# A change to a kernel

A Trainium2 kernel in Tile. Each change is traced through the code before it is run; then its result is given, and at the end why.

## The inputs

From the reference program:

~~~python
D_MODEL = 1024
BATCH = 1
SEQ = 512
DEPTH = 2
HEAD_DIM = 64
N_MIX_HEADS = D_MODEL // HEAD_DIM
A_Q_HEADS = N_MIX_HEADS // 2
A_KV_HEADS = 2
B_Q_HEADS = N_MIX_HEADS - A_Q_HEADS
B_KV_HEADS = 2
MIX_WIDTH = (A_Q_HEADS + B_Q_HEADS) * HEAD_DIM
QA_W = A_Q_HEADS * HEAD_DIM
KVA_W = A_KV_HEADS * HEAD_DIM
QB_W = B_Q_HEADS * HEAD_DIM
KVB_W = B_KV_HEADS * HEAD_DIM
IN_WIDTH = QA_W + 2 * KVA_W + QB_W + 2 * KVB_W
SPLITS = [QA_W, QA_W + KVA_W, QA_W + 2 * KVA_W, QA_W + 2 * KVA_W + QB_W,
          QA_W + 2 * KVA_W + QB_W + KVB_W]
BLOCK = 128
WINDOW = 128
GRID_W = 64
ROPE_THETA = 10000.0
ROPE_FREQS = HEAD_DIM // 4
PEER_HEADS = 8
PEER_NKEYS = 128
PEER_EXPERTS = PEER_NKEYS * PEER_NKEYS
PEER_DKEY = 256
PEER_TOPK = 16
PEER_CHUNK = 128
DEEPNORM_ALPHA = (2.0 * DEPTH) ** 0.25
DEEPNORM_BETA = (8.0 * DEPTH) ** -0.25
LN_EPS = 1e-5
RMS_EPS = 1e-6
NEG_INF = -1e30
kernel_name = 'hymba_axial_window_peer_encoder'
_drawn_inputs = setup_inputs
def setup_inputs(seed: int = 0) -> dict:
    key = jax.random.key(seed)
    ks = jax.random.split(key, 24)
    L, D = DEPTH, D_MODEL
    beta = DEEPNORM_BETA
    def nrm(k, shape, std):
        return jax.random.normal(k, shape, jnp.float32) * std
    x = nrm(ks[0], (BATCH, SEQ, D), 1.0)
    ln_in_g = 1.0 + nrm(ks[1], (D,), 0.02)
    ln_in_b = nrm(ks[2], (D,), 0.02)
    col_scale = jnp.concatenate([
        jnp.ones((QA_W + KVA_W,), jnp.float32), jnp.full((KVA_W,), beta, jnp.float32),
        jnp.ones((QB_W + KVB_W,), jnp.float32), jnp.full((KVB_W,), beta, jnp.float32)])
    w_in = nrm(ks[3], (L, D, IN_WIDTH), D ** -0.5) * col_scale
    qn_g = 1.0 + nrm(ks[4], (L, HEAD_DIM), 0.02)
    kn_g = 1.0 + nrm(ks[5], (L, HEAD_DIM), 0.02)
    sink = nrm(ks[6], (L, B_Q_HEADS), 0.5)
    gn_a_g = 1.0 + nrm(ks[7], (L, QA_W), 0.02)
    gn_b_g = 1.0 + nrm(ks[8], (L, QB_W), 0.02)
    w_o = nrm(ks[9], (L, MIX_WIDTH, D), beta * MIX_WIDTH ** -0.5)
    ln1_g = 1.0 + nrm(ks[10], (L, D), 0.02)
    ln1_b = nrm(ks[11], (L, D), 0.02)
    peer_wq = nrm(ks[12], (L, D, PEER_HEADS * PEER_DKEY), D ** -0.5)
    peer_keys = nrm(ks[13], (L, PEER_HEADS, 2, PEER_NKEYS, PEER_DKEY // 2), (PEER_DKEY // 2) ** -0.5)
    peer_u = nrm(ks[14], (L, PEER_EXPERTS, D), D ** -0.5)
    peer_v = nrm(ks[15], (L, PEER_EXPERTS, D), beta * (PEER_HEADS * PEER_TOPK) ** -0.5)
    ln2_g = 1.0 + nrm(ks[16], (L, D), 0.02)
    ln2_b = nrm(ks[17], (L, D), 0.02)
    return {'x': x, 'ln_in_g': ln_in_g, 'ln_in_b': ln_in_b, 'w_in': w_in,
            'qn_g': qn_g, 'kn_g': kn_g, 'sink': sink, 'gn_a_g': gn_a_g, 'gn_b_g': gn_b_g,
            'w_o': w_o, 'ln1_g': ln1_g, 'ln1_b': ln1_b, 'peer_wq': peer_wq,
            'peer_keys': peer_keys, 'peer_u': peer_u, 'peer_v': peer_v,
            'ln2_g': ln2_g, 'ln2_b': ln2_b}
def setup_inputs(seed=0):
    import zlib
    import numpy as np
    out = dict(_drawn_inputs(seed))
    spreads = {}
    factors = {'qn_g': 8.0,
     'kn_g': 8.0,
     'sink': 8.0,
     'gn_a_g': 6.721,
     'gn_b_g': 8.0,
     'peer_wq': 2.685,
     'peer_keys': 2.678,
     'peer_u': 2.948,
     'peer_v': 2.681}
    for name, (base, spread) in spreads.items():
        noise = np.random.default_rng([zlib.crc32(name.encode()), seed]).standard_normal(out[name].shape)
        drawn = base * np.exp(spread * noise) if base else spread * noise
        out[name] = __import__('jax').numpy.asarray(drawn.astype(out[name].dtype))
    for name, factor in factors.items():
        out[name] = (out[name] * factor).astype(out[name].dtype)
    return out
~~~

## The kernel

This version passes the check below. Parts that the changes do not touch are left out, as marked.

~~~python
import math
from contextlib import ExitStack
import concourse.bass as bass
import concourse.tile as tile
from concourse import mybir
from concourse._compat import with_exitstack
F32 = mybir.dt.float32
F32R = mybir.dt.float32r
F16 = mybir.dt.float16
BF16 = mybir.dt.bfloat16
I32 = mybir.dt.int32
U32 = mybir.dt.uint32
AF = mybir.ActivationFunctionType
ALU = mybir.AluOpType
AX = mybir.AxisListType
P = 128
D = 1024
KD = D // P
S = 512
NC = S // P
L = 2
HD = 64
NE = 16384
NB = 128
PH = 8
TK = 16
J = PH * TK
LN_EPS = 1e-5
RMS_EPS = 1e-6
ALPHA = (2.0 * L) ** 0.25
NEG = -1e30
GS = 2.0 ** 15
TG = 32
NX = 32
GB = 4
LEAD = 24
REST = 3
AHEAD = 1
PAD = 8
NTAIL = 6
NCAND = [TK // (a + 1) for a in range(TK)]
COFF = [sum(NCAND[:a]) for a in range(TK)]
NCD = sum(NCAND)
@with_exitstack
def encoder_kernel(ctx: ExitStack, tc: tile.TileContext, x, ln_in_g, ln_in_b, w_in, qn_g, kn_g, sink,
                   gn_a_g, gn_b_g, w_o, ln1_g, ln1_b, peer_wq, peer_keys, peer_ut, peer_u, peer_v,
                   ln2_g, ln2_b, ident_c, cos_c, sin_c, dist_c, iota4_c, look_c, out):
    nc = tc.nc
    v, act, pe, pool = nc.vector, nc.scalar, nc.tensor, nc.gpsimd
    MUL, ADD, SUB, MAX, EQ = ALU.mult, ALU.add, ALU.subtract, ALU.max, ALU.is_equal
    gat = [0]
    dense = [1, 2, 3]
    T0 = dense[0] * P
    ND = len(dense) * P
    NA = ND - NX
    NQ = P // NX
    NTG = ND // TG
    cp = ctx.enter_context(tc.tile_pool(name="cp", bufs=1))
    sm = ctx.enter_context(tc.tile_pool(name="sm", bufs=2))
    ws = ctx.enter_context(tc.tile_pool(name="ws", bufs=4))
    dr = ctx.enter_context(tc.tile_pool(name="dr", bufs=1, space=bass.MemoryType.DRAM))
    ps = ctx.enter_context(tc.tile_pool(name="ps", bufs=1, space=bass.MemoryType.PSUM))
    def sbuf(name, bufs=1, side="left"):
        return tc.alloc_tile_pool(name=name, bufs=bufs, side=side, reuse_waits="tile")
    def acc_bank(nm):
        return ps.tile([P, 512], F32, tag="acc", name=nm, bufs=6)
    def mm_bank(nm):
        return ps.tile([P, 512], F32, tag="mm", name=nm, bufs=2)
    def bc(ap, shape):
        return ap.to_broadcast(shape)
    h = cp.tile([P, NC, D], F32, name="h")
    i1f = cp.tile([P, NC, J], F16, name="i1f")
    i2f = cp.tile([P, NC, J], F16, name="i2f")
    gte = cp.tile([P, NC, J], F32, name="gte")
    def rsqrt(src, scale, eps, n, nm):
        a = sm.tile([P, 16], F32, tag="rs_a", name=nm + "a")[:, :n]
        y = sm.tile([P, 16], F32, tag="rs_y", name=nm + "y", bufs=4)[:, :n]
        t = sm.tile([P, 16], F32, tag="rs_t", name=nm + "t")[:, :n]
        v.tensor_scalar(a, src, float(scale), float(eps), op0=MUL, op1=ADD)
        v.tensor_scalar(y.bitcast(I32), a.bitcast(I32), -0.5, 1597463007.0, op0=MUL, op1=ADD)
        for _ in range(3):
            v.scalar_tensor_tensor(t, y, -0.5, y, op0=MUL, op1=MUL)
            v.tensor_tensor(out=t, in0=t, in1=a, op=MUL)
            v.scalar_tensor_tensor(y, t, 1.5, y, op0=ADD, op1=MUL)
        return y
    def bload(src, n, tag):
        t = sm.tile([P, n], F32, tag=tag, name=tag, bufs=1)
        nc.sync.dma_start(t, src[None, :].to_broadcast([P, n]))
        return t
    def moments(st):
        mv = sm.tile([P, 2], F32, tag="ln_mv", name="ln_mv")
        v.bn_aggr(out=mv, in_=st.rearrange("p a b -> p (a b)"))
        return mv[:, 0:1], rsqrt(mv[:, 1:2], 1.0, LN_EPS, 1, "lnr")
    def norm_steps(c, g_t, b_t):
        hc = h[:, c, :]
        st = sm.tile([P, 2, 6], F32, tag="ln_st", name="ln_st")
        for i in range(2):
            v.bn_stats(out=st[:, i, :], in_=hc[:, i * 512:(i + 1) * 512])
        yield
        mean, r = moments(st)
        yield
        v.scalar_tensor_tensor(hc, hc, mean, g_t, op0=SUB, op1=MUL)
        yield
        v.scalar_tensor_tensor(hc, hc, r, b_t, op0=MUL, op1=ADD)
    def layer_norm(c, g_t, b_t):
        for _ in norm_steps(c, g_t, b_t):
            pass
    def transpose_rows(src, dst, nm, lo=None, gain=None, halves=(0, 1)):
        for q in halves:
            qs = slice(q * 4, (q + 1) * 4)
            b = acc_bank(nm)
            for i in range(4):
                k = q * 4 + i
                pe.transpose(b[:, i * P:(i + 1) * P], src[:, k * P:(k + 1) * P], ident)
            bv = b.rearrange("p (k t) -> p k t", k=4)
            if gain is not None:
                v.tensor_tensor(out=dst[:, qs, :], in0=bv, in1=bc(gain[:, qs, None], [P, 4, P]), op=MUL)
            else:
                act.copy(dst[:, qs, :], bv)
            if lo is not None:
                v.tensor_tensor(out=lo[:, qs, :], in0=bv, in1=dst[:, qs, :].bitcast(F32), op=SUB)
    def norm_group(cs, g_t, b_t):
        n = len(cs)
        mv = sm.tile([P, NC, 2], F32, tag="ln_mg", name="ln_mg", bufs=1)
        for i, c in enumerate(cs):
            st = sm.tile([P, 2, 6], F32, tag="ln_st", name="ln_st")
# ... lines 127 to 134 left out
    def load_w(src, nm):
        t = ws.tile([P, 2048], F32, tag="wst", name=nm)
        nc.sync.dma_start(t, src)
        return t
    def load_x(c):
        nc.sync.dma_start(h[:, c, :], x[c * P:(c + 1) * P, :])
    load_x(0)
    g_in = bload(ln_in_g, D, "ln_g")
    b_in = bload(ln_in_b, D, "ln_b")
    ident = cp.tile([P, P], F32, name="ident")
    nc.sync.dma_start(ident, ident_c)
    load_x(1)
    w_first = [load_w(w_in[0, 0], "w_k")]
# ... lines 148 to 150 left out
    def first_norm(c):
        hc = h[:, c, :]
        jk = ws.tile([P, 2048], F32, tag="wst", name="sq")[:, :D]
        s1 = sm.tile([P, 2], F32, tag="fn_s", name="fn_s")
        mean = sm.tile([P, 2], F32, tag="fn_m", name="fn_m")
        act.activation(jk, hc, AF.Copy, accum_out=s1[:, 0:1])
        v.tensor_scalar(mean[:, 0:1], s1[:, 0:1], -1.0 / D, None, op0=MUL)
        v.tensor_scalar(mean[:, 1:2], s1[:, 0:1], 1.0 / D, None, op0=MUL)
        act.activation(jk, hc, AF.Square, bias=mean[:, 0:1], accum_out=s1[:, 1:2])
        r = rsqrt(s1[:, 1:2], 1.0 / D, LN_EPS, 1, "fnr")
        v.scalar_tensor_tensor(hc, hc, mean[:, 1:2], g_in, op0=SUB, op1=MUL)
        v.scalar_tensor_tensor(hc, hc, r, b_in, op0=MUL, op1=ADD)
    layer_norm(0, g_in, b_in)
    iota4 = ws.tile([P, 2048], F32, tag="wst", name="iota4").bitcast(F16)[:, :P * 4]
    nc.sync.dma_start(iota4, iota4_c)
    iota2 = cp.tile([P, P, 2], F16, name="iota2")
    v.tensor_copy(iota2, iota4.rearrange("p (n t) -> p n t", t=4)[:, :, 0:2])
    sel = cp.tile([P, P], F32, name="sel")
    v.tensor_scalar(sel, ident, 0.0, None, op0=MUL)
    for q in range(NQ):
        v.tensor_tensor(out=sel[:, P - NX:], in0=sel[:, P - NX:], in1=ident[:, q * NX:(q + 1) * NX], op=ADD)
    look = cp.tile([P, 3, TK, 8], F16, name="look")
    nc.sync.dma_start(look.rearrange("p a k j -> p (a k j)"), look_c)
    cos = cp.tile([P, NC, HD], F32, name="cos")
    sin = cp.tile([P, NC, HD], F32, name="sin")
    dist = cp.tile([P, 384], BF16, name="dist")
# ... lines 177 to 179 left out
    for l in range(L):
# ... lines 181 to 188 left out
        gn = sm.tile([P, KD], F32, tag="gn", name="gn", bufs=1)
# ... lines 190 to 192 left out
        def rotary_tables(g_t):
            for fn, src in (("c", cos), ("s", sin)):
                t = pj.tile([P, NC, HD], F32, tag="tab" + fn, name="tab" + fn, bufs=1)
                pool.tensor_tensor(out=t, in0=src, in1=bc(g_t[:, None, :], [P, NC, HD]), op=MUL)
                tabs[fn] = t
        def norm_keys(kr, ms):
            nr = pj.tile([P, 3, 8, HD], F32, tag="nr", name="nr", bufs=1)
            xn, t2 = (nr[:, i].rearrange("p (c n) d -> p c n d", c=NC) for i in (1, 2))
            s4 = [P, NC, 2, HD]
            r = rsqrt(ms.rearrange("p c n -> p (c n)"), 1.0 / HD, RMS_EPS, NC * 2, "nk").rearrange("p (c n) -> p c n", n=2)
            v.tensor_tensor(out=xn, in0=kr[:, :, 0:2, :], in1=bc(r[:, :, :, None], s4), op=MUL)
            v.tensor_tensor(out=t2, in0=xn, in1=bc(tabs["s"][:, :, None, :], s4), op=MUL)
            v.tensor_tensor(out=xn, in0=xn, in1=bc(tabs["c"][:, :, None, :], s4), op=MUL)
            for c in range(NC):
                xr, tr, dr_ = (t[:, c, 0:2, :].rearrange("p n (a f) -> p (n a) f", a=2) for t in (xn, t2, kr))
                v.tensor_tensor(out=dr_[:, :, :16], in0=xr[:, :, :16], in1=tr[:, :, 16:], op=ADD)
                v.tensor_tensor(out=dr_[:, :, 16:], in0=xr[:, :, 16:], in1=tr[:, :, :16], op=ADD)
        def norm_rope(src, n, c, dst):
            nr = pj.tile([P, 3, 8, HD], F32, tag="nr", name="nr", bufs=1)
            sq, xn, t2 = (nr[:, i, :n, :] for i in range(3))
            ms = sm.tile([P, 8], F32, tag="nr_ms", name="nr_ms")[:, :n]
# ... lines 214 to 224 left out
        vN = ac.tile([P, NC, 256], F32, name="vN")
        khh = ac.tile([P, 4, S], F32R, name="khh")
        kll = ac.tile([P, 4, S], F32R, name="kll")
        qall = ac.tile([P, NC, D], F32, tag="q", name="q")
        order = dense + gat
        pj = sbuf(f"pj{l}", bufs=2)
        hTh = pj.tile([P, KD, S], F32R, name="hTh", bufs=1)
        hTl = xq.tile([P, 2 * KD * ND + PAD], F32R, tag="x", name="hTl")[:, :KD * S].rearrange("p (k t) -> p k t", k=KD)
        def load_split(src, nm, w=None):
            w = load_w(src, nm) if w is None else w
            r = []
            for i in range(2):
                x_ = w[:, i * D:(i + 1) * D]
                hi = pj.tile([P, 4, 256], F32R, tag="whi", name="whi", bufs=4)
                lo = pj.tile([P, 4, 256], F32R, tag="wlo", name="wlo", bufs=4)
                act.copy(hi.rearrange("p k n -> p (k n)"), x_)
                v.tensor_tensor(out=lo.rearrange("p k n -> p (k n)"), in0=x_,
                                in1=hi.rearrange("p k n -> p (k n)").bitcast(F32), op=SUB)
                r.append((hi, lo))
            return r
        def proj(c, w, nm):
            b = acc_bank(nm)
            cs = slice(c * P, (c + 1) * P)
            for k in range(KD):
                hi, lo = w[k // 4]
                pe.matmul(b[:, :256], hTh[:, k, cs], hi[:, k % 4, :], start=k == 0, stop=False)
                pe.matmul(b[:, :256], hTh[:, k, cs], lo[:, k % 4, :], start=False, stop=False)
                pe.matmul(b[:, :256], hTl[:, k, cs], hi[:, k % 4, :], start=False, stop=k == KD - 1)
            return b
        rotary_tables(gk)
        kr = pj.tile([P, NC, 4, HD], F32, tag="kr", name="kr", bufs=1)
        kms = sm.tile([P, NC, 2], F32, tag="k_ms", name="k_ms", bufs=1)
        wk = wv = None
        for c in gat + dense:
            cs = slice(c * P, (c + 1) * P)
            transpose_rows(h[:, c, :], hTh[:, :, cs], f"tr_h{c}", lo=hTl[:, :, cs])
            if c == gat[0]:
                wk = load_split(w_in[l, 0], "w_k", w_first[0] if l == 0 else None)
            if l == 0 and c != dense[-1]:
                first_norm(c + 1)
            if c == gat[0]:
                wv = load_split(w_in[l, 1], "w_v", w_first[1] if l == 0 else None)
            b = proj(c, wk, "ps_k")
            act.copy(kr[:, c].rearrange("p a d -> p (a d)"), b[:, :256])
            sq = pj.tile([P, 3, 8, HD], F32, tag="nr", name="nr", bufs=1)[:, 0, :2, :]
# ... lines 270 to 274 left out
        def flip_k(c):
            kh = pj.tile([P, 4, 2, HD], F32R, tag="kh", name="kh", bufs=1)
            kl = pj.tile([P, 4, 2, HD], F32R, tag="kl", name="kl", bufs=1)
            kx = bc(kr[:, c, :, None, :], [P, 4, 2, HD])
            act.copy(kh, kx)
            v.tensor_tensor(out=kl, in0=kx, in1=kh.bitcast(F32), op=SUB)
            for src, dst in ((kh, khh), (kl, kll)):
                b = acc_bank("ps_kt")
                for i in range(4):
                    pe.transpose(b[:, i * P:(i + 1) * P], src[:, i].rearrange("p a d -> p (a d)").bitcast(F32), ident)
                act.copy(dst[:, :, c * P:(c + 1) * P], b.rearrange("p (a t) -> p a t", a=4))
        rotary_tables(gq)
# ... lines 287 to 307 left out
        def begin(c, part):
            if part == 0:
                st[c] = dict(qT=at_.tile([P, 16, P], F32R, tag="qT", name="qT", bufs=2),
                             den=sm.tile([P, 16], F32, tag="den", name="den"),
                             ms=sm.tile([P, 16], F32, tag="oms", name="oms"),
                             o=ao.tile([P, 16, HD], F32, tag="o", name="o", bufs=2),
                             m8=sm.tile([P, 8], F32, tag="m8", name="m8"))
            q2 = at_.tile([P, 4, 2, HD], F32R, tag="q2", name="q2", bufs=4)
            x_ = qall[:, c, part * 256:(part + 1) * 256].rearrange("p (n d) -> p n d", n=4)
            act.copy(q2[:, :, 0, :], x_)
            v.tensor_tensor(out=q2[:, :, 1, :], in0=x_, in1=q2[:, :, 0, :].bitcast(F32), op=SUB)
            st[c].setdefault("q2", {})[part] = q2
        def flip_q(c, part):
            q2 = st[c]["q2"].pop(part)
            b = acc_bank("ps_qt")
            for i in range(4):
                pe.transpose(b[:, i * P:(i + 1) * P], q2[:, i].rearrange("p a d -> p (a d)").bitcast(F32), ident)
            act.copy(st[c]["qT"][:, part * 4:(part + 1) * 4, :], b.rearrange("p (a t) -> p a t", a=4))
        def span(c, hd):
            return (0, NC) if hd < 8 else (max(0, c - 1), min(NC, c + 2))
        def scores(c, hd):
# ... lines 329 to 337 left out
            pt = at_.tile([P, 512], F32, tag="p", name="p", bufs=3)
            den = s_["den"][:, hd:hd + 1]
            if isa:
                nm = sm.tile([P, 1], F32, tag="nm", name="nm", bufs=4)
                v.tensor_reduce(out=nm, in_=b[:, :n], axis=AX.X, op=MAX, negate=True)
                act.activation(pt[:, :n], b[:, :n], AF.Exp, bias=nm, accum_out=den)
            else:
# ... lines 345 to 347 left out
                mx = sm.tile([P, 1], F32, tag="mx", name="mx", bufs=4)
# ... lines 349 to 354 left out
        def flip(c, hd, pt):
            c0, c1 = span(c, hd)
            n = (c1 - c0) * P
            b = acc_bank("ps_pt")
            for i in range(c1 - c0):
                pe.transpose(b[:, i * P:(i + 1) * P], pt[:, i * P:(i + 1) * P], ident)
            pT = at_.tile([P, 512], F32, tag="pT", name="pT", bufs=3)
            if hd % 4 == 3 or c in order[2:]:
                act.copy(pT[:, :n], b[:, :n])
            else:
                v.tensor_copy(pT[:, :n], b[:, :n])
            return pT
        def values(c, hd, pT):
            c0, c1 = span(c, hd)
            g = (hd % 8) // 4
            v0 = 0 if hd < 8 else P
            b = mm_bank("ps_o")
            for i in range(c1 - c0):
                pe.matmul(b[:, :P], pT[:, i * P:(i + 1) * P], vN[:, c0 + i, v0:v0 + P],
                          start=i == 0, stop=i == c1 - c0 - 1)
            act.copy(st[c]["o"][:, hd, :], b[:, g * HD:(g + 1) * HD])
            sq = sm.tile([P, HD], BF16, tag="osq", name="osq", bufs=1)
            act.activation(sq, b[:, g * HD:(g + 1) * HD], AF.Square, accum_out=st[c]["ms"][:, hd:hd + 1])
        def finish(c):
            s_ = st[c]
            den, o = s_["den"], s_["o"]
            es = sm.tile([P, 8], F32, tag="es", name="es")
# ... lines 382 to 393 left out
        def mix(c, i, ws_):
# ... lines 395 to 407 left out
            if oT[1] is not None:
                if i == 0:
                    st[c]["qs"] = at_.tile([P, 4, 6], F32, tag="ln_qs", name="ln_qs", bufs=2)
                v.bn_stats(out=st[c]["qs"][:, i, :], in_=hs)
        def norm_pair(c, half):
            if half == 0:
                mv = sm.tile([P, 2], F32, tag="ln_mv", name="ln_mv")
                v.bn_aggr(out=mv, in_=st[c]["qs"].rearrange("p a b -> p (a b)"))
                st[c]["mr"] = mv[:, 0:1], rsqrt(mv[:, 1:2], 1.0, LN_EPS, 1, "lnr")
            mean, r = st[c]["mr"]
            hs = slice(half * 512, (half + 1) * 512)
            hc = h[:, c, hs]
            v.scalar_tensor_tensor(hc, hc, mean, g_1[:, hs], op0=SUB, op1=MUL)
            v.scalar_tensor_tensor(hc, hc, r, b_1[:, hs], op0=MUL, op1=ADD)
        def flip_out(c, half):
            x_ = ao.tile([P, KD, P], F32, tag="oT", name="oT", bufs=1) if half == 0 else st[c]["oTx"]
            st[c]["oTx"] = x_
            if half == 0:
                st[c]["oT"] = x_, None
                if c in order[:2]:
                    if c == order[0]:
                        t = xq.tile([P, 2 * KD * ND + PAD], F32R, tag="x", name="oTp")
# ... lines 430 to 438 left out
        Q = dr.tile([P, PH, 2, P], F32, tag="Q", name=f"Q{l}")
        def sub_keys(cs, xT):
            n = len(cs) * P
            def load(hd):
                ky = kp.tile([P, 2, P], F32, tag="keys", name="keys")
                w = load_w(peer_wq[l, hd], "w_pq").rearrange("p (k n) -> p k n", k=KD)
                nc.sync.dma_start(ky.rearrange("p a n -> p (a n)"), peer_keys[l][:, hd * 256:(hd + 1) * 256])
                return w, ky
            def split(w, p_):
                wp = w[:, :, p_ * P:(p_ + 1) * P]
                if xl is None:
                    return wp, None
                hi = kq.tile([P, KD, P], F32R, tag="wqh", name="wqh")
                act.copy(hi, wp)
                lo = kq.tile([P, KD, P], F32R, tag="wql", name="wql")
                v.tensor_tensor(out=lo, in0=wp, in1=hi.bitcast(F32), op=SUB)
                return hi, lo
            def rank(hd, ky, qq):
                for ci, c in enumerate(cs):
# ... lines 458 to 461 left out
                    sc = kp.tile([P, 2, P], F32, tag="psc", name="psc", bufs=3)
# ... lines 463 to 473 left out
            for hd in range(PH):
                w, ky = cur
                qq = []
                for p_ in range(2):
# ... lines 478 to 492 left out
                    t = kp.tile([P, 256], F32, tag=f"pq{p_}", name="pq")[:, :n]
# ... lines 494 to 501 left out
        def tk_state(c):
            return dict(sv=tp.tile([P, 2, PH, TK], F32, tag="sv", name="sv", bufs=3),
                        ix=tp.tile([P, 2, PH, TK], U32, tag="ix", name="ix", bufs=3))
        def top16(rows):
            for i in range(2):
                es = slice(i * 8, i * 8 + 8)
                for vals, pos, s_ in rows:
                    v.max(vals[:, es], s_)
                for vals, pos, s_ in rows:
                    v.max_index(pos[:, es], vals[:, es], s_)
                if i == 0:
                    for vals, pos, s_ in rows:
                        v.match_replace(out=s_, in_to_replace=vals[:, es], in_values=s_, imm_value=-3e38)
                yield
        def top_keys(st, hd, sc):
            yield from top16([(st["sv"][:, p_, hd, :], st["ix"][:, p_, hd, :], sc[:, p_, :]) for p_ in range(2)])
        def fold(t, dst):
            for n in (8, 4, 2):
                v.tensor_tensor(out=t[:, :n, :], in0=t[:, :n, :], in1=t[:, n:2 * n, :], op=ADD)
            v.tensor_tensor(out=dst, in0=t[:, 0, :], in1=t[:, 1, :], op=ADD)
        def pair_tiles():
            def small(tag, shape, dt):
                return pt.tile(shape, dt, tag=tag, name=tag, bufs=1)
            return dict(cd=small("cd", [P, PH, NCD], F32), ts=small("ts", [P, PH, TK], F32),
                        pu=small("pu", [P, PH, TK], U32), pos=small("pos", [P, J], F16),
                        xf=small("xf", [P, 2, TK, PH], F16), df=small("df", [P, TK, PH], F16),
                        of=small("of", [P, J], F16),
                        ge=small("ge", [P, TK, J], F16), t1=small("t1", [P, TK, J], F16))
# ... lines 530 to 558 left out
            def per_head(t):
                return bc(t[:, :, None, :], b8)
            def table(i):
                return bc(look[:, i, :, None, :], b8)
            def wide(t):
                return bc(t.rearrange("p (j e) -> p j e", e=8)[:, None, :, :], b8)
# ... lines 565 to 585 left out
        def soft(c0, c1):
            n = c1 - c0
            act.activation(gte[:, c0:c1, :], gte[:, c0:c1, :], AF.Exp)
            yield
            gc = gte[:, c0:c1, :].rearrange("p c (k h) -> p c h k", h=PH)
            gs = sm.tile([P, 3, PH], F32, tag="gs", name="gs", bufs=1)[:, :n]
            v.tensor_reduce(out=gs, in_=gc, axis=AX.X, op=ADD)
            v.reciprocal(gs, gs)
            v.tensor_tensor(out=gc, in0=gc, in1=bc(gs[:, :, :, None], [P, n, PH, TK]), op=MUL)
        def top_pairs(c):
            for _ in pair_steps(tks[c], c, pair_tiles()):
                pass
# ... lines 598 to 600 left out
        def flip_x(g, ci, half):
            if (ci, half) == (0, 0):
                if g == 0:
                    t = xq.tile([P, 2 * KD * ND + PAD], F32R, tag="x", name="xT")[:, :2 * KD * ND].rearrange("p (i k t) -> p i k t", i=2, k=KD)
                    xTs["d"] = t[:, 0], t[:, 1]
                    xTs[g] = t[:, 0, :, :2 * P], t[:, 1, :, :2 * P]
                else:
                    pl, tag = (ac, "q") if g == 1 else (pt, "xT")
                    xTs[g] = pl.tile([P, KD, P], F32, tag=tag, name=f"xT{g}", bufs=1), None
            c = groups[g][ci]
            hi, lo = (t if t is None else t[:, :, ci * P:(ci + 1) * P] for t in xTs[g])
            transpose_rows(h[:, c, :], hi, f"tr_x{c}", lo=lo, halves=(half,))
            if (g, half) == (1, 1):
                hi_, lo_ = (t[:, :, 2 * P:] for t in xTs["d"])
                act.copy(hi_, hi)
                v.tensor_tensor(out=lo_, in0=hi, in1=hi_.bitcast(F32), op=SUB)
        def start(g):
            for c in groups[g]:
                if c in dense:
                    tks[c] = tk_state(c)
            return sub_keys(groups[g], xTs[g])
        later = {}
        def at(i, f, *a):
            later.setdefault(i, []).append((f, a))
        first = []
        def mix2(cs, j):
            w = load_w(w_o[l, j], "w_o").rearrange("p (k n) -> p k n", k=KD)
            ws_ = [(w, None)]
            if len(cs) > 1:
                ws_ = []
                for i in range(2):
                    x_ = w[:, i * 4:(i + 1) * 4, :]
                    hi = kq.tile([P, 4, 256], F32R, tag="wqh", name="woh")
                    lo = kq.tile([P, 4, 256], F32R, tag="wql", name="wol")
# ... lines 635 to 646 left out
        for i in range(n + 3):
# ... lines 648 to 659 left out
            if 0 <= i - 3 < n:
                c, hd = hs_[i - 3]
                values(c, hd, pTs.pop(i - 3))
                if hd == 15:
                    finish(c)
                    if c != order[3]:
                        at(i + 4, flip_out, c, 0)
                        at(i + 5, flip_out, c, 1)
                    if c == order[1]:
                        for j in range(4):
                            at(i + 6 + j, mix2, order[:2], j)
                        for u in range(2):
                            for half in range(2):
                                at(i + 9, norm_pair, order[u], half)
                        for u in range(2):
                            for half in range(2):
                                at(i + 12 + 2 * u + half, flip_x, 0, u, half)
                        at(i + 16, lambda: first.append(start(0)))
                        for u in range(16, 32):
                            if u % 4:
                                at(i + u, lambda: next(first[0]))
                    if c == order[2]:
                        for j in range(4):
                            at(i + 6 + j, mix2, [c], j)
                        at(i + 9, layer_norm, c, g_1, b_1)
                        for half in range(2):
                            at(i + 13 + half, flip_x, 1, 0, half)
        assert not later
        last = order[3]
        one, two = first[0], start(1)
        for _ in one:
            pass
        for _ in range(2):
            next(two)
        for half in range(2):
            flip_out(last, half)
            next(two)
        for j in range(4):
            mix2([last], j)
        layer_norm(last, g_1, b_1)
        at_.release()
        pt = sbuf(f"pt{l}", side="right")
        for _ in range(4):
            next(two)
        top_pairs(order[0])
        for half in range(2):
            flip_x(2, 0, half)
        next(two)
        top_pairs(order[1])
        for _ in two:
            pass
        ao.release()
        kq.release()
        ac.release()
        gp = sbuf(f"ge{l}")
        xp = sbuf(f"x{l}")
        lp = sbuf(f"lg{l}")
        flat = {}
        fl = [gp.tile([P, 3, P], F32, tag="ge", name="fl", bufs=LEAD) for _ in range(3)]
# ... lines 719 to 722 left out
        def gates():
# ... lines 724 to 726 left out
            i12 = pt.tile([P, 2, 3, P], F32, tag="i12", name="i12", bufs=1)
# ... lines 728 to 745 left out
        for tag in ("uh", "ul"):
            up.tile([P, KD, P], F32R, tag=tag, name=tag)
# ... lines 748 to 751 left out
        def acts():
            for g2 in range(NB // 2):
                ut = load_w(peer_ut[l, g2], "ut")
                for bi in range(2):
                    us = ut[:, bi * D:(bi + 1) * D]
                    b = mm_bank("ps_a")
                    uh = up.tile([P, KD, P], F32R, tag="uh", name="uh")
                    ul = up.tile([P, KD, P], F32R, tag="ul", name="ul")
# ... lines 760 to 767 left out
                    ge = gp.tile([P, ND], F32, tag="ge", name="ge", bufs=LEAD)
# ... lines 769 to 773 left out
        for _ in start(2):
            pass
        STEPS = NA // 8
        am = acts()
        for _ in range(AHEAD):
# ... lines 779 to 782 left out
        kp.release()
        sp = sbuf(f"sp{l}", bufs=2, side="right")
        sp.tile([P, 8, P, 2], F16, tag="o12", name="o12")
        for tag in ("ah", "al"):
            sp.tile([P, 4, P, 2], F16, tag=tag, name=tag)
        sp.tile([P, NB, TG], F32, tag="stg", name="stg", bufs=1)
        gg0 = xp.tile([P, NTG, GB, TG], F32, tag="gg", name="gg", bufs=2)
        vts = []
        def load_v(g2):
            vt = ws.tile([P, 2, D], F32, tag="wst", name="vt")
            r0 = l * NE + g2 * 256
            nc.sync.dma_start(vt, peer_v[r0:r0 + 256, :].rearrange("(b p) d -> p b d", p=P))
            vts.append(vt)
        def load_g(t, blk, t0, t1):
            nc.sync.dma_start(t[:, t0:t1].rearrange("p a b t -> p a (b t)"),
                              G[t0:t1, :, blk:blk + GB, :].rearrange("a p b t -> p a (b t)"))
        G = dr.tile([NTG, P, NB, TG], F32, tag="G", name=f"G{l}")
        def spread():
            for c in dense:
                for tg in range(P // TG):
                    stg = (sp, lp)[tg % 2].tile([P, NB, TG], F32, tag="stg", name="stg", bufs=1)
                    gi = (c * P + tg * TG - T0) // TG
                    if gi == NTG - 1:
                        pool.memset(stg[:, :, TG - NX:], 0.0)
                    for t8 in range((TG if gi < NTG - 1 else TG - NX) // 8):
                        gh, glf, gl, iT = flat[c]
                        o = tg * TG + t8 * 8
                        shp = [P, 4, P, 2]
                        def tv(ap):
                            return bc(ap[:, o:o + 8].rearrange("p (q t) -> p q t", t=2)[:, :, None, :], shp)
                        sh2 = [P, 8, P, 2]
                        o12 = sp.tile(sh2, F16, tag="o12", name="o12")
                        o1, o2 = o12[:, 0:4], o12[:, 4:8]
                        iu = iT[:, o // 8].rearrange("p a (q t) -> p (a q) t", t=2)
                        a_h = sp.tile(shp, F16, tag="ah", name="ah")
                        a_l = sp.tile(shp, F16, tag="al", name="al")
                        v.tensor_tensor(out=o12, in0=bc(iota2[:, None, :, :], sh2), in1=bc(iu[:, :, None, :], sh2), op=EQ)
                        v.tensor_tensor(out=a_h, in0=o1, in1=tv(gh), op=MUL)
                        v.tensor_tensor(out=a_l[:, :3], in0=o1[:, :3], op=MUL,
                                        in1=bc(gl[:, o:o + 6].rearrange("p (q t) -> p q t", t=2)[:, :, None, :], [P, 3, P, 2]))
                        for t in range(2):
                            act.activation(a_l[:, 3, :, t], o1[:, 3, :, t], AF.Copy, scale=glf[:, o + 6 + t:o + 7 + t])
                        for q in range(2):
                            b = acc_bank("ps_g")
                            for t in range(4):
                                bs = b[:, t * P:(t + 1) * P]
                                r, e = q * 2 + t // 2, t % 2
                                pe.matmul(bs, o2[:, r, :, e], a_h[:, r, :, e], start=True, stop=False)
                                pe.matmul(bs, o2[:, r, :, e], a_l[:, r, :, e], start=False, stop=True)
                            t0 = t8 * 8 + q * 4
                            act.copy(stg[:, :, t0:t0 + 4], b.rearrange("p (t n) -> p n t", t=4))
                        yield
                    def keep(n0, n1):
                        nc.sync.dma_start(G[gi, :, n0:n1, :], stg[:, n0:n1, :])
                    if gi < NTG - 1:
                        keep(0, 2 * GB)
                        keep(2 * GB, NB)
                        continue
                    load_v(0)
                    with tc.manual_schedule(engines={mybir.EngineType.SP}):
                        load_g(gg0, 0, 0, gi)
                        keep(0, 2 * GB)
                        load_g(gg0, 0, gi, NTG)
                        keep(2 * GB, NB)
        for i, _ in enumerate(spread()):
            if (i + 1) * (LEAD - REST - AHEAD) // STEPS > i * (LEAD - REST - AHEAD) // STEPS:
                next(am)
        while len(gel) < LEAD:
            next(am)
        sp.release()
        ep = sbuf(f"ex{l}", bufs=2, side="right")
        ep.tile([P, D], F32R, tag="vh", name="vh")
        ep.tile([P, D], F32R, tag="vl", name="vl")
        ep.tile([P, NTG, TG], F32, tag="w", name="w")
        ep.tile([P, ND], F32R, tag="wh", name="wh")
        ep.tile([P, ND], F32R, tag="wl", name="wl")
        jobs = []
        slots = lp.tile([P, 4, D], F32, tag="stg", name="gt", bufs=1)
        used = [0]
        places_ = [slots[:, i, :] for i in range(4)]
        def slot(s=None):
            if s is not None:
                return slots[:, s, :]
            used[0] += 1
            i = used[0] % len(places_)
            if callable(places_[i]):
                places_[i] = places_[i]()
            return places_[i]
        def gather(src, ix, s=None):
            t = slot(s)
            pool.indirect_dma_start(out=t, out_offset=None, in_=src,
                                    in_offset=bass.IndirectOffsetOnAxis(ap=ix, axis=0))
            return t
        def places(c):
            idx = ep.tile([P, J], I32, tag="idx", name="idx", bufs=1)
            fx = ep.tile([P, J], F32, tag="fx", name="fx", bufs=1)
            return idx, fx
        def to_rows(c, idx, fx):
            v.tensor_scalar(fx, i1f[:, c, :], 128.0, float(l * NE), op0=MUL, op1=ADD)
            v.tensor_tensor(out=idx, in0=fx, in1=i2f[:, c, :], op=ADD)
        qc = dense[-1]
        qr = slice(P - NX, P)
        JQ = J // NQ
        idx = places(qc)
        ep.tile([P, J], F32, tag="ga", name="ga", bufs=1)
        ep.tile([P, J], F32, tag="gw", name="gw", bufs=1)
        qacc = ep.tile([P, D], F32, tag="gacc0", name="qacc", bufs=1)
        hq = ep.tile([P, D], F32, tag="gacc1", name="hq", bufs=1)
        ep.tile([P, 112], BF16, tag="line", name="line", bufs=1)
        qi = ep.tile([P, JQ], I32, tag="qi", name="qi", bufs=1)
        qg, qa, qw = (ep.tile([P, JQ], F32, tag=t, name=t, bufs=1) for t in ("qg", "qa", "qw"))
        to_rows(qc, *idx)
        for q in range(NQ):
            rs, js = slice(q * NX, (q + 1) * NX), slice(q * JQ, (q + 1) * JQ)
            nc.sync.dma_start(qi[rs, :], idx[0][qr, js])
            nc.sync.dma_start(hq[rs, :], h[qr, qc, :])
            nc.sync.dma_start(qg[rs, :], gte[qr, qc, js])
        def qujob(j):
            t = gather(peer_u, qi[:, j:j + 1])
            v.tensor_tensor_reduce(out=t, in0=t, in1=hq, op0=MUL, op1=ADD, scale=1.0,
                                   scalar=0.0, accum_out=qa[:, j:j + 1])
            if j == JQ - 1:
                act.activation(qw, qa, AF.Gelu)
                v.tensor_tensor(out=qw, in0=qw, in1=qg, op=MUL)
        def qvjob(j, s):
            t = gather(peer_v, qi[:, j:j + 1], s)
            if j == 0:
                v.tensor_scalar(qacc, t, qw[:, j:j + 1], None, op0=MUL)
            else:
                v.scalar_tensor_tensor(qacc, t, qw[:, j:j + 1], qacc, op0=MUL, op1=ADD)
        def qsum(n):
            ns = slice(n * 512, (n + 1) * 512)
            pe.matmul(accb[qc, n], sel, qacc[:, ns], start=False, stop=False)
        for c in gat:
            idx, fx = places(c)
            def rank(c=c, idx=idx, fx=fx):
                sx = ep.tile([P, D], F32, tag="gacc1", name="sx", bufs=1)
# ... lines 920 to 947 left out
                places_.append(lambda: ep.tile([P, D], F32, tag="gacc1", name="gt4", bufs=1))
            ranks = rank()
            a_ = ep.tile([P, J], F32, tag="ga", name="ga", bufs=1)
            w_ = ep.tile([P, J], F32, tag="gw", name="gw", bufs=1)
            acc = []
            def ujob(j, c=c, a_=a_, w_=w_, idx=idx):
                t = gather(peer_u, idx[:, j:j + 1])
                v.tensor_tensor_reduce(out=t, in0=t, in1=h[:, c, :], op0=MUL, op1=ADD, scale=1.0,
                                       scalar=0.0, accum_out=a_[:, j:j + 1])
                if j == J - 1:
                    act.activation(w_, a_, AF.Gelu)
                    v.tensor_tensor(out=w_, in0=w_, in1=gte[:, c, :], op=MUL)
            def vjob(j, acc=acc, w_=w_, c=c, idx=idx):
                t = gather(peer_v, idx[:, j:j + 1])
                if j == 0:
                    acc.append(ep.tile([P, D], F32, tag="gacc0", name="gacc", bufs=1))
                    v.tensor_scalar(acc[0], t, w_[:, j:j + 1], None, op0=MUL)
                else:
                    v.scalar_tensor_tensor(acc[0], t, w_[:, j:j + 1], acc[0], op0=MUL, op1=ADD)
            def tail(c=c, acc=acc):
                hc = h[:, c, :]
                v.scalar_tensor_tensor(hc, hc, ALPHA, acc[0], op0=MUL, op1=ADD)
                yield
                yield from norm_steps(c, g_2, b_2)
            steps = tail()
            jobs += [(qujob, j) for j in range(JQ)]
            rk = [(lambda j, ranks=ranks: next(ranks, None), j) for j in range(37)]
            qv = [(lambda j: qvjob(j, 2 + j % 2 if j < 16 else None), j) for j in range(JQ)]
            for i in range(37):
                jobs += rk[i:i + 1] + (qv[i - 1:i] if 1 <= i < 17 else [])
            jobs += qv[16:] + [(qsum, n) for n in range(2)]
            jobs += [(ujob, j) for j in range(J)] + [(vjob, j) for j in range(J)]
            jobs += [(lambda j, steps=steps: next(steps, None), j) for j in range(6)]
        g_2 = bload(ln2_g[l], D, "ln_g")
        b_2 = bload(ln2_b[l], D, "ln_b")
# ... lines 983 to 986 left out
        def combine(c, n, blk, wh, wl, vh, vl):
            ci = dense.index(c)
            cs = slice(ci * P, (ci + 1) * P)
            ns = slice(n * 512, (n + 1) * 512)
            b = accb[c, n]
            pe.matmul(b, wh[:, cs], vh[:, ns], start=blk == 0, stop=False)
            pe.matmul(b, wh[:, cs], vl[:, ns], start=False, stop=False)
            pe.matmul(b, wl[:, cs], vh[:, ns], start=False, stop=blk == NB - 1)
        gg = None
        parts = []
        done = [0]
        def more(want):
            while done[0] < want:
                f, j = jobs[done[0]]
                done[0] += 1
                f(j)
        def one(blk):
            more(min(done[0] + 1, len(jobs) * sum(pace[:blk + 1]) // sum(pace)))
        between.append(one)
        pace = [0 if b < 3 or b >= NB - 6 else 3 if b < NB - LEAD else 1 for b in range(NB)]
        with tc.manual_schedule(engines={mybir.EngineType.DVE}):
            for g2 in range(NB // 2):
                if g2 > 0:
                    load_v(g2)
                vt = vts[g2]
                if g2 == 0:
                    gg = gg0
                elif (g2 * 2) % GB == 0:
                    gg = xp.tile([P, NTG, GB, TG], F32, tag="gg", name="gg", bufs=2)
                    load_g(gg, g2 * 2, 0, NTG)
                for bi in range(2):
                    blk = g2 * 2 + bi
                    if len(gel) < NB:
                        next(am)
                    turn = max(0, blk + LEAD - NB) % 3
                    if turn == 1:
                        t = xTs["d"][blk // 3 % 2].rearrange("p k n -> p (k n)")
                        vh, vl, wh, wl = t[:, :D], t[:, D:2 * D], t[:, 2 * D:2 * D + ND], t[:, 2 * D + ND:2 * (D + ND)]
                    else:
                        vp, tg_h, tg_l = (up, "uh", "ul") if turn else (ep, "vh", "vl")
                        vh = vp.tile([P, D], F32R, tag=tg_h, name="vh")
                        vl = vp.tile([P, D], F32R, tag=tg_l, name="vl")
                        wp, tg_h, tg_l, nb = (gp, "ge", "ge", LEAD) if turn else (ep, "wh", "wl", None)
                        wh = wp.tile([P, ND], F32R, tag=tg_h, name="wh", bufs=nb)
                        wl = wp.tile([P, ND], F32R, tag=tg_l, name="wl", bufs=nb)
# ... lines 1032 to 1034 left out
                    w_ = ep.tile([P, NTG, TG], F32, tag="w", name="w")
# ... lines 1036 to 1048 left out
        for c in dense:
            st = sm.tile([P, 2, 6], F32, tag="ln_st", name="ln_st")
# ... lines 1051 to 1075 left out
    def blocks(w, n):
        return w.reshape(L, KD, P, n, 256).transpose(0, 3, 2, 1, 4).reshape(L, n, P, KD * 256)
    w = a["w_in"]
    qa, ka, va, qb, kb, vb = np.split(w, [512, 640, 768, 1280, 1408], axis=-1)
    w_in = blocks(np.concatenate([ka, kb, va, vb, qa, qb], axis=-1), 6)
# ... lines 1081 to 1101 left out
def kernel(**inputs):
# ... lines 1103 to 1109 left out
    for i, a in enumerate(_layout(inputs)):
# ... lines 1111 to 1113 left out
        args.append(nc.dram_tensor(name, a.shape, _mybir.dt.from_np(a.dtype), kind="ExternalInput").ap())
    args.append(nc.dram_tensor("out_dram", (S, D), F32, kind="ExternalOutput").ap())
# ... lines 1116 to 1120 left out
~~~

## The check

Each version is built for the chip and then run in the instruction-level simulator with its race detector on. The run must end, and the outputs must be finite and agree with the reference within bounds. A version can fail by a data race, a semaphore race, a deadlock, NaN or inf, wrong values, a read of memory that it has not written, or a refusal by the build. The simulator fills memory that was never written with NaN and refuses most reads of bytes that still belong to an earlier tile. Tile gives a tile its slot at its first write; tiles of one tag take their slots in the order in which the code first writes them, while other ready work may be reordered; a deadlock over slots is found when the kernel is built. The race detector takes semaphore waits and drains, with what follows from them, as order. Queue order serves between TensorE's matmuls and transposes, except in the row-tile case below; on another engine it does not order a compute instruction's write after an earlier compute instruction's read, whatever the distance. It also counts as data races, when nothing orders them, two engines on one PSUM bank and 32-partition quadrant, reads included; two matmuls from different row tiles of one tiling mode into one bank and quadrant; and two Pool instructions in which different Q7 cores both read or both write the same 16 partitions, the cores being counted from each operand's start partition. A wait on an engine's compute instruction covers its earlier compute instructions. Most reads of SBUF or PSUM bytes last written under another tensor's name are refused, padding included.

## Change 1, to the kernel above

~~~diff
--- before.py
+++ after.py
@@ -55,6 +55,7 @@
     NA = ND - NX
     NQ = P // NX
     NTG = ND // TG
+    NR = NTG - NX // TG
     cp = ctx.enter_context(tc.tile_pool(name="cp", bufs=1))
     sm = ctx.enter_context(tc.tile_pool(name="sm", bufs=2))
     ws = ctx.enter_context(tc.tile_pool(name="ws", bufs=4))
@@ -91,7 +92,7 @@
         mv = sm.tile([P, 2], F32, tag="ln_mv", name="ln_mv")
         v.bn_aggr(out=mv, in_=st.rearrange("p a b -> p (a b)"))
         return mv[:, 0:1], rsqrt(mv[:, 1:2], 1.0, LN_EPS, 1, "lnr")
-    def norm_steps(c, g_t, b_t):
+    def norm_steps(c, g_t, b_t, parts=1):
         hc = h[:, c, :]
         st = sm.tile([P, 2, 6], F32, tag="ln_st", name="ln_st")
         for i in range(2):
@@ -101,7 +102,9 @@
         yield
         v.scalar_tensor_tensor(hc, hc, mean, g_t, op0=SUB, op1=MUL)
         yield
-        v.scalar_tensor_tensor(hc, hc, r, b_t, op0=MUL, op1=ADD)
+        for i in range(parts):
+            hs = slice(i * D // parts, (i + 1) * D // parts)
+            v.scalar_tensor_tensor(hc[:, hs], hc[:, hs], r, b_t[:, hs], op0=MUL, op1=ADD)
     def layer_norm(c, g_t, b_t):
         for _ in norm_steps(c, g_t, b_t):
             pass
@@ -160,15 +163,13 @@
         r = rsqrt(s1[:, 1:2], 1.0 / D, LN_EPS, 1, "fnr")
         v.scalar_tensor_tensor(hc, hc, mean[:, 1:2], g_in, op0=SUB, op1=MUL)
         v.scalar_tensor_tensor(hc, hc, r, b_in, op0=MUL, op1=ADD)
-    layer_norm(0, g_in, b_in)
+    for _ in norm_steps(0, g_in, b_in, 2):
+        pass
     iota4 = ws.tile([P, 2048], F32, tag="wst", name="iota4").bitcast(F16)[:, :P * 4]
     nc.sync.dma_start(iota4, iota4_c)
     iota2 = cp.tile([P, P, 2], F16, name="iota2")
     v.tensor_copy(iota2, iota4.rearrange("p (n t) -> p n t", t=4)[:, :, 0:2])
     sel = cp.tile([P, P], F32, name="sel")
-    v.tensor_scalar(sel, ident, 0.0, None, op0=MUL)
-    for q in range(NQ):
-        v.tensor_tensor(out=sel[:, P - NX:], in0=sel[:, P - NX:], in1=ident[:, q * NX:(q + 1) * NX], op=ADD)
     look = cp.tile([P, 3, TK, 8], F16, name="look")
     nc.sync.dma_start(look.rearrange("p a k j -> p (a k j)"), look_c)
     cos = cp.tile([P, NC, HD], F32, name="cos")
@@ -257,9 +258,11 @@
         wk = wv = None
         for c in gat + dense:
             cs = slice(c * P, (c + 1) * P)
+            if c == gat[0] and l == 0:
+                wk = load_split(w_in[l, 0], "w_k", w_first[0])
             transpose_rows(h[:, c, :], hTh[:, :, cs], f"tr_h{c}", lo=hTl[:, :, cs])
-            if c == gat[0]:
-                wk = load_split(w_in[l, 0], "w_k", w_first[0] if l == 0 else None)
+            if c == gat[0] and l > 0:
+                wk = load_split(w_in[l, 0], "w_k")
             if l == 0 and c != dense[-1]:
                 first_norm(c + 1)
             if c == gat[0]:
@@ -272,6 +275,10 @@
             b = proj(c, wv, "ps_v")
             act.copy(vN[:, c, :], b[:, :256])
         norm_keys(kr, kms)
+        if l == 0:
+            v.tensor_scalar(sel, ident, 0.0, None, op0=MUL)
+            for q in range(NQ):
+                v.tensor_tensor(out=sel[:, P - NX:], in0=sel[:, P - NX:], in1=ident[:, q * NX:(q + 1) * NX], op=ADD)
         def flip_k(c):
             kh = pj.tile([P, 4, 2, HD], F32R, tag="kh", name="kh", bufs=1)
             kl = pj.tile([P, 4, 2, HD], F32R, tag="kl", name="kl", bufs=1)
@@ -673,9 +680,9 @@
                                 at(i + 9, norm_pair, order[u], half)
                         for u in range(2):
                             for half in range(2):
-                                at(i + 12 + 2 * u + half, flip_x, 0, u, half)
-                        at(i + 16, lambda: first.append(start(0)))
-                        for u in range(16, 32):
+                                at(i + 13 + 2 * u + half, flip_x, 0, u, half)
+                        at(i + 17, lambda: first.append(start(0)))
+                        for u in range(17, 32):
                             if u % 4:
                                 at(i + u, lambda: next(first[0]))
                     if c == order[2]:
@@ -702,9 +709,10 @@
         for _ in range(4):
             next(two)
         top_pairs(order[0])
+        for _ in range(4):
+            next(two)
         for half in range(2):
             flip_x(2, 0, half)
-        next(two)
         top_pairs(order[1])
         for _ in two:
             pass
@@ -787,6 +795,7 @@
             sp.tile([P, 4, P, 2], F16, tag=tag, name=tag)
         sp.tile([P, NB, TG], F32, tag="stg", name="stg", bufs=1)
         gg0 = xp.tile([P, NTG, GB, TG], F32, tag="gg", name="gg", bufs=2)
+        pool.memset(gg0[:, NR:], 0.0)
         vts = []
         def load_v(g2):
             vt = ws.tile([P, 2, D], F32, tag="wst", name="vt")
@@ -800,11 +809,11 @@
         def spread():
             for c in dense:
                 for tg in range(P // TG):
-                    stg = (sp, lp)[tg % 2].tile([P, NB, TG], F32, tag="stg", name="stg", bufs=1)
                     gi = (c * P + tg * TG - T0) // TG
-                    if gi == NTG - 1:
-                        pool.memset(stg[:, :, TG - NX:], 0.0)
-                    for t8 in range((TG if gi < NTG - 1 else TG - NX) // 8):
+                    if gi == NR:
+                        break
+                    stg = (sp, lp)[(tg + 1) % 2].tile([P, NB, TG], F32, tag="stg", name="stg", bufs=1)
+                    for t8 in range(TG // 8):
                         gh, glf, gl, iT = flat[c]
                         o = tg * TG + t8 * 8
                         shp = [P, 4, P, 2]
@@ -834,7 +843,7 @@
                         yield
                     def keep(n0, n1):
                         nc.sync.dma_start(G[gi, :, n0:n1, :], stg[:, n0:n1, :])
-                    if gi < NTG - 1:
+                    if gi < NR - 1:
                         keep(0, 2 * GB)
                         keep(2 * GB, NB)
                         continue
@@ -842,7 +851,7 @@
                     with tc.manual_schedule(engines={mybir.EngineType.SP}):
                         load_g(gg0, 0, 0, gi)
                         keep(0, 2 * GB)
-                        load_g(gg0, 0, gi, NTG)
+                        load_g(gg0, 0, gi, NR)
                         keep(2 * GB, NB)
         for i, _ in enumerate(spread()):
             if (i + 1) * (LEAD - REST - AHEAD) // STEPS > i * (LEAD - REST - AHEAD) // STEPS:
@@ -897,8 +906,8 @@
             nc.sync.dma_start(qi[rs, :], idx[0][qr, js])
             nc.sync.dma_start(hq[rs, :], h[qr, qc, :])
             nc.sync.dma_start(qg[rs, :], gte[qr, qc, js])
-        def qujob(j):
-            t = gather(peer_u, qi[:, j:j + 1])
+        def qujob(j, s):
+            t = gather(peer_u, qi[:, j:j + 1], s)
             v.tensor_tensor_reduce(out=t, in0=t, in1=hq, op0=MUL, op1=ADD, scale=1.0,
                                    scalar=0.0, accum_out=qa[:, j:j + 1])
             if j == JQ - 1:
@@ -970,11 +979,12 @@
                 yield
                 yield from norm_steps(c, g_2, b_2)
             steps = tail()
-            jobs += [(qujob, j) for j in range(JQ)]
+            qu = [(lambda j: qujob(j, j % 4 if j < 24 else 2 + j % 2), j) for j in range(JQ)]
             rk = [(lambda j, ranks=ranks: next(ranks, None), j) for j in range(37)]
             qv = [(lambda j: qvjob(j, 2 + j % 2 if j < 16 else None), j) for j in range(JQ)]
-            for i in range(37):
-                jobs += rk[i:i + 1] + (qv[i - 1:i] if 1 <= i < 17 else [])
+            jobs += qu[:26] + rk[:1] + qu[26:]
+            for i in range(1, 37):
+                jobs += rk[i:i + 1] + (qv[i - 1:i] if i < 17 else [])
             jobs += qv[16:] + [(qsum, n) for n in range(2)]
             jobs += [(ujob, j) for j in range(J)] + [(vjob, j) for j in range(J)]
             jobs += [(lambda j, steps=steps: next(steps, None), j) for j in range(6)]
@@ -1013,7 +1023,9 @@
                     gg = gg0
                 elif (g2 * 2) % GB == 0:
                     gg = xp.tile([P, NTG, GB, TG], F32, tag="gg", name="gg", bufs=2)
-                    load_g(gg, g2 * 2, 0, NTG)
+                    if g2 * 2 == GB:
+                        pool.memset(gg[:, NR:], 0.0)
+                    load_g(gg, g2 * 2, 0, NR)
                 for bi in range(2):
                     blk = g2 * 2 + bi
                     if len(gel) < NB:
~~~

### Trace

1. Hunks in order.
- `NR = NTG - NX // TG`: ND = 384, NTG = 12, NR = 11.
- `norm_steps` gets `parts`; the last op is split over column slices of `h`.
- Chunk 0's first norm uses parts = 2. The `sel` fill leaves the prologue.
- For l = 0, `load_split` of `w_k` (tags `whi`, `wlo`) moves ahead of `transpose_rows`.
- The `sel` fill is placed after `norm_keys`, for l = 0 only.
- `flip_x` for group 0 and `start(0)` move one step later; the `next(first[0])` range starts at 17.
- Four `next(two)` replace one, ahead of `flip_x(2, ...)`.
- `pool.memset(gg0[:, NR:], 0.0)` is added (tag `gg`, bufs 2).
- `spread` skips gi = 11, swaps the `sp`/`lp` parity of `stg`, and moves the last-group branch to gi = 10.
- `qujob` takes a fixed slot of `slots`.
- The job list is reordered, with `rk[0]` after 26 `qu` jobs.
- In the main loop `load_g` covers groups 0..10, and the memset is issued only when `g2 * 2 == GB`.

2. `norm_steps` with parts = 2 gives slices 0:512 and 512:1024 of `hc` and `b_t`, which cover D. With parts = 1 the slice is 0:1024. The three yields are unchanged.

3. `sel` is read only in `qsum`, late in each layer. It is now written at l = 0 after `norm_keys`, from `ident`, which the prologue DMA loaded. It lives in `cp`, so layer 1 reads the same tile. The write precedes the first read.

4. `load_split` for l = 0 reads `w_first[0]`, loaded in the prologue. `wk` takes two `whi` and two `wlo` tiles and `wv` two more of each, four against bufs = 4. On the `wst` tag only the release of `w_first[0]` comes earlier.

5. Step schedule. `start(0)` sits at i+17, after the last `flip_x` at i + 13 + 2 + 1 = i+16. The range 17..31 with `u % 4` nonzero yields 17, 18, 19, 21, 22, 23, 25, 26, 27, 29, 30, 31, twelve calls. The old range 16..31 dropped 16, so it also gave twelve. At i+17 the `start` entry is appended before the `next`, so `first[0]` exists provided the list runs in order; the dispatch lines are left out. `flip_x(1, 0, half)` is at i'+13 with i' = i+16, so it follows group 0's creation of `xTs["d"]` at i+13.

6. Is `two` exhausted early? Old explicit calls: 2 + 2 + 4 + 1 = 9. New: 2 + 2 + 4 + 4 = 12. `one` and `two` both come from `sub_keys`, and `one` survives twelve `next` calls in the passing code. Twelve is therefore reachable if the yield count does not depend on `cs`; the yields of `sub_keys` are left out.

7. `spread`. For c = 1, gi = 0..3; for c = 2, gi = 4..7; for c = 3, gi = 8, 9, 10, and tg = 3 gives gi = 11 = NR and breaks. Yields are 11 × 4 = 44, equal to STEPS = 352 // 8 = 44. The old code gave gi = 11 zero inner trips, so the count was 44 as well. At gi = 10: `load_g(gg0, 0, 0, 10)` reads G[0:10], written by earlier `keep` calls. `keep(0, 8)` then writes G[10, :, 0:8], and `load_g(gg0, 0, 10, 11)` reads blocks 0:4 of it. G[11] is never written, and the printed `load_g` calls no longer read it.

8. `stg` parity. tg = 0 now picks `lp`, tg = 1 `sp`, tg = 2 `lp`, tg = 3 `sp`. The last `stg`, gi = 10 with tg = 2, is in `lp`, and `slots` later takes that tag's single slot after `keep(2 * GB, NB)` has read it. Each `stg` is fully written by four trips of eight columns.

9. `gg` tiles in the main loop. GB = 4, so a new tile is made whenever g2 is even and above 0.
- g2 = 0 uses `gg0`: group 11 from the memset, groups 0..10 from `load_g`. It is complete.
- g2 = 2: `g2 * 2 == GB` holds. The memset writes `gg[:, 11:]` and the load writes 0..10. This tile takes the second slot and is complete.
- g2 = 4: `gg = xp.tile([P, NTG, GB, TG], ...)` is a third tile and reuses the slot of `gg0`. 8 ≠ 4, so there is no memset. `load_g(gg, 8, 0, NR)` writes only `t[:, 0:11]`.
- g2 = 62, the last, is the same: group 11 is unwritten under the tile.

Per partition the tile holds 12 × 4 × 32 × 4 = 6144 bytes, and bytes 5632..6143 are group 11. For the tile of g2 = 4 those bytes were last written by the memset on `gg0`, an earlier tile. They do hold zeros, but the simulator refuses most reads of bytes that still belong to an earlier tile.

10. Is group 11 read? The line that reads `gg` is left out (1032 to 1048). The printed lines fix its extent. `w_` is `[P, NTG, TG]`, twelve groups, and the diff does not touch it. `wh` and `wl` are `[P, ND]`, and `combine` for c = 3 reads `wh[:, 256:384]`, which includes columns 352..383, group 11. The passing code zero-filled `stg` for gi = 11 and loaded groups `0, NTG` into every `gg`, so those columns were fed from `gg`. No hunk changes the consumer, and the new memsets on `gg[:, NR:]` serve that same read. At blk = 8 (g2 = 4, bi = 0) the consumer therefore reads group 11 of a tile whose only writer stopped at group 10.

11. Memset legality. `gg0[:, 11:]` is fp32 SBUF on all 128 partitions, which GpSimd may write. Its bytes are disjoint from those of `load_g`. Tile orders it after the slot's release and before the reader.

12. Jobs. `qu` j = 0..23 uses slots j % 4, and j = 24..31 uses slots 2 and 3. `rk[0]` comes after j = 25, and the remaining `qu` jobs keep off slots 0 and 1, as `qv` j < 16 does. Each gather writes its slot before the reduce reads it. The count is 32 + 37 + 32 as before, and `qv[0]` follows `qu[31]`, which writes `qw`. `hq` shares tag `gacc1` (bufs 1) with `sx`, and `hq` is read until `qu[31]`. If `rk[0]` wrote `sx` on VectorE inside the manual schedule, a slot deadlock would follow; the body of `rank` is left out, so the point stays open. `used[0]` no longer advances by 32.

13. Weighing. The build-time risks of steps 6 and 12 depend on omitted lines, and nothing printed shows a fault there. The fault of steps 9 and 10 follows from the printed allocation, the memset condition and the load range, and it occurs on every schedule. The expected first failure is in layer 0 at blk = 8, as a refused read of `gg[:, 11]` bytes that belong to `gg0`.

Verdict before the run: it reads memory that it has not written, or goes out of bounds (chance of passing: 14 in 100).

### Result

The version read memory that it had not written, or went out of bounds.

~~~text
RuntimeError: Attempt to read data for sbuf tensor gg_7702 (id: 1006) accessed memory that's potentially conflicting with
  - gg_5051 (line 797, id: 693)
~~~

## Trying a fix

Step 9 found this fault and step 10 its reader: `gg_7702` is a main-loop tile in the slot of `gg_5051`, whose line 797 is the `gg0` allocation. Each `gg` needs its own zeros in group 11, so the `g2 * 2 == GB` guard must go.

~~~diff
--- before.py
+++ after.py
@@ -1024,6 +1024,5 @@
                 elif (g2 * 2) % GB == 0:
                     gg = xp.tile([P, NTG, GB, TG], F32, tag="gg", name="gg", bufs=2)
-                    if g2 * 2 == GB:
-                        pool.memset(gg[:, NR:], 0.0)
+                    pool.memset(gg[:, NR:], 0.0)
                     load_g(gg, g2 * 2, 0, NR)
                 for bi in range(2):
~~~

Every `gg` after `gg0` now gets group 11 from the memset and groups 0 to 10 from `load_g`, so all twelve groups belong to the tile being read. No space is added. Each memset waits for the slot's earlier readers and joins the gathers on Pool in program order, so a slot deadlock is unlikely. The build already passed the open point of step 12; a later fault in the reordered jobs or left-out lines remains the main risk. Chance of passing: 86 in 100.

The patched version passed the check.

The run confirms that zeroing group 11 of every `gg` ends the refused read, and that nothing behind it fails; it was not run on a chip. It gives up zeroing once per slot: 30 more memsets per layer, each waiting for its slot's earlier readers. Two `gg` tiles allocated once and refilled would be another place to mend. "in program order" is not assured: `tc.manual_schedule` there names only DVE.

## Why change 1 failed

The rule is the checker's: most reads of SBUF or PSUM bytes last written under another tensor's name are refused, this one among them. In the original kernel `load_g(gg, g2 * 2, 0, NTG)` wrote all twelve groups of every tile after `gg0`, and two other `load_g` calls filled `gg0`. Only the checker objects: both slots were zeroed once and `load_g` stops at group 10, so a chip would read zeros, provided the unprinted reader does not write `gg` (not run). On that condition the added memsets only write zeros over zeros: the patch changes no value and only satisfies the checker.

The trace in hindsight. Steps 9 and 10 decided it. Step 10 inferred the read from the shapes of `w_` and `wh`, since the reader is left out; the message confirms a read of such bytes. Steps 5, 6 and 12 also rested on left-out lines. The patched version keeps the shifted schedule, the twelve `next(two)` calls and the reordered jobs, and it passes, so the early exhaustion of step 6 and the `gacc1` deadlock of step 12 do not occur.

To carry over. When a change narrows the load into a rotating tile and fills the remainder by memset, check that every tile of the tag whose remainder is read gets that fill, not just one tile per slot. The checker refuses most reads of bytes left by an earlier tile, even when they hold the right zeros.
